# A change to a kernel

A Trainium2 kernel in Tile. Each change is traced through the code before it is run; then its result is given, and at the end why.

## The inputs

From the reference program:

~~~python
D_MODEL = 1024
BATCH = 1
SEQ = 256
DEPTH = 2
HEAD_DIM = 128
MOBA_HEADS = 4
RET_HEADS = 4
MOBA_BLOCK = 256
MOBA_TOPK = 3
MOBA_QCHUNK = 32
RET_CHUNK = 128
CONV_WIDTH = 3
PEER_HEADS = 8
PEER_NKEYS = 128
PEER_NEXPERTS = PEER_NKEYS * PEER_NKEYS
PEER_TOPK = 16
PEER_DKEY = 256
PEER_TOKCHUNK = 128
ROPE_THETA = 10000.0
EPS = 1e-6
N_EVEN = (DEPTH + 1) // 2
N_ODD = DEPTH // 2
MOBA_W = MOBA_HEADS * HEAD_DIM
RET_W = RET_HEADS * HEAD_DIM
EVEN_SPLITS = (MOBA_W, MOBA_W, MOBA_W, RET_W, RET_W, RET_W, RET_W)
EVEN_IN = sum(EVEN_SPLITS)
EVEN_OUT_IN = MOBA_W + RET_W
kernel_name = "moba_retention_shortconv_peer_hybrid"
_drawn_inputs = setup_inputs
def setup_inputs(seed: int = 0) -> dict:
    key = jax.random.key(seed)
    ks = jax.random.split(key, 16)
    f32 = jnp.float32
    nrm = lambda k, shape, sc: jax.random.normal(k, shape, f32) * sc
    return {
        "x": nrm(ks[0], (BATCH, SEQ, D_MODEL), 1.0),
        "norm_mix": 1.0 + nrm(ks[1], (DEPTH, D_MODEL), 0.02),
        "norm_ffn": 1.0 + nrm(ks[2], (DEPTH, D_MODEL), 0.02),
        "even_w_in": nrm(ks[3], (N_EVEN, D_MODEL, EVEN_IN), D_MODEL ** -0.5),
        "even_w_out": nrm(ks[4], (N_EVEN, EVEN_OUT_IN, D_MODEL), EVEN_OUT_IN ** -0.5),
        "odd_w_in": nrm(ks[5], (N_ODD, D_MODEL, 3 * D_MODEL), D_MODEL ** -0.5),
        "odd_conv": nrm(ks[6], (N_ODD, CONV_WIDTH, D_MODEL), CONV_WIDTH ** -0.5),
        "odd_w_out": nrm(ks[7], (N_ODD, D_MODEL, D_MODEL), D_MODEL ** -0.5),
        "peer_w_q": nrm(ks[8], (DEPTH, D_MODEL, PEER_HEADS * PEER_DKEY), D_MODEL ** -0.5),
        "peer_sub_keys": nrm(ks[9], (DEPTH, PEER_HEADS, 2, PEER_NKEYS, PEER_DKEY // 2), (PEER_DKEY // 2) ** -0.5),
        "peer_u": nrm(ks[10], (DEPTH, PEER_NEXPERTS, D_MODEL), D_MODEL ** -0.5),
        "peer_v": nrm(ks[11], (DEPTH, PEER_NEXPERTS, D_MODEL), 0.1),
        "final_norm": 1.0 + nrm(ks[12], (D_MODEL,), 0.02),
    }
def setup_inputs(seed=0):
    import zlib
    import numpy as np
    out = dict(_drawn_inputs(seed))
    spreads = {}
    factors = {'norm_ffn': 5.115, 'final_norm': 2.886}
    for name, (base, spread) in spreads.items():
        noise = np.random.default_rng([zlib.crc32(name.encode()), seed]).standard_normal(out[name].shape)
        drawn = base * np.exp(spread * noise) if base else spread * noise
        out[name] = __import__('jax').numpy.asarray(drawn.astype(out[name].dtype))
    for name, factor in factors.items():
        out[name] = (out[name] * factor).astype(out[name].dtype)
    return out
~~~

## The kernel

This version passes the check below. Parts that the changes do not touch are left out, as marked.

~~~python
from contextlib import ExitStack
import numpy as np
import concourse.bass as bass
import concourse.tile as tile
from concourse import mybir
from concourse._compat import with_exitstack
F32 = mybir.dt.float32
F32R = mybir.dt.float32r
BF16 = mybir.dt.bfloat16
F16 = mybir.dt.float16
U32 = mybir.dt.uint32
AF = mybir.ActivationFunctionType
OP = mybir.AluOpType
AX = mybir.AxisListType
PSUM = bass.MemoryType.PSUM
P = 128
S = 256
D = 1024
ND = D // P
# ... lines 20 to 24 left out
NK = 128
# ... lines 26 to 31 left out
TG = 96
TD = S - TG
STEPS = TG
SUB = 32
RAW = 8
ROWS = 2
MORE = 4
GT = 4
# ... lines 40 to 53 stand in the diff
C_ST = C_IO + P
# ... lines 55 to 61 stand in the diff
M_DEC = M_MASK + 3 * P
M_N = M_DEC + NH * 3 * P
def shape_constants():
    c = np.zeros((P, C_N), np.float32)
# ... lines 66 to 71 stand in the diff
    m = np.zeros((P, M_N), np.float32)
    half = HD // 2
    inv = (np.float32(10000.0) ** (-np.arange(half, dtype=np.float32) / np.float32(half))).astype(np.float32)
    ang = (np.arange(S, dtype=np.float32)[:, None] * inv[None, :]).astype(np.float32).astype(np.float64)
    cos = np.cos(ang)
    sin = np.sin(ang)
    cc = np.concatenate([cos, cos], axis=1).reshape(2, P, HD)
    ss = np.concatenate([-sin, sin], axis=1).reshape(2, P, HD)
    for th in range(2):
        m[:, M_COS + th * HD:M_COS + (th + 1) * HD] = cc[th]
        m[:, M_SIN + th * HD:M_SIN + (th + 1) * HD] = ss[th]
    idx = np.arange(P)
    diag = np.where(idx[None, :] <= idx[:, None], 0.0, -1.0e30)
    m[:, M_MASK:M_MASK + P] = diag
    m[:, M_MASK + 2 * P:M_MASK + 3 * P] = diag
    for h in range(NH):
        lg = np.log(1.0 - 2.0 ** (-5.0 - h))
        d0 = idx[None, :] - idx[:, None]
        dg = np.where(d0 >= 0, np.exp(lg * np.maximum(d0, 0)), 0.0) * SCALE
        off = np.exp(lg * (d0 + P)) * SCALE
# ... lines 92 to 96 left out
class Stream:
    SPLIT = 2
    def __init__(self, ctx, tc, srcs):
        self.nc = tc.nc
        self.srcs = srcs
        self.raw_pool = ctx.enter_context(tc.tile_pool(name="wraw", bufs=RAW))
        self.hi_pool = ctx.enter_context(tc.tile_pool(name="whi", bufs=3))
        self.lo_pool = ctx.enter_context(tc.tile_pool(name="wlo", bufs=3))
        self.more = None
        self.end = 0
        self.raw = {}
        self.part = {}
        self.nl = 0
        self.ns = 0
        self.nu = 0
    def _load(self):
        i = self.nl
        self.nl += 1
        t = self.raw_pool.tile([P, D], F32, tag="raw", name=f"raw{i}")
        src = self.srcs[i]
        (self.nc.scalar if len(src) > 2 and src[2] else self.nc.sync).dma_start(t, src[0])
        self.raw[i] = t
    def whole(self, i):
        return self.srcs[i][1] is None
    def _split(self):
        i = self.ns
        self.ns += 1
# ... lines 124 to 130 stand in the diff
        eng = self.nc.gpsimd if self.srcs[i][1] else self.nc.vector
        eng.tensor_tensor(lo, t, hi.bitcast(F32), OP.subtract)
        self.part[i] = (hi, lo)
    def deep(self, pool, n, deeper):
        self.more = (pool, pool)
        self.deeper = deeper
        self.end = self.nu + n
    def depth(self):
        return self.SPLIT + (2 if self.ns < self.end else 0)
    def free(self, i):
        return i < 0 or (i < self.nu if self.whole(i) else i < self.ns)
    def ahead(self, extra=0):
        n = len(self.srcs)
        while True:
            if self.nl < n and self.free(self.nl - RAW):
                self._load()
            elif self.ns < min(n, self.nu + extra + self.depth()) and self.ns < self.nl:
# ... lines 148 to 150 left out
    def loads(self):
        while self.nl < len(self.srcs) and self.free(self.nl - RAW):
            self._load()
    def parts(self):
        self._split()
        self.loads()
    def next(self, ahead=True):
# ... lines 158 to 164 left out
        return self.part.pop(i)
@with_exitstack
def trunk_kernel(ctx, tc, x, small, cst, mcst, ew_in, ew_out, ow_in, ow_out, wq, keys, pu, pv, pun, gains, out):
# ... lines 168 to 170 left out
    gp = nc.gpsimd
    pe = nc.tensor
    pers = ctx.enter_context(tc.tile_pool(name="pers", bufs=1))
# ... lines 174 to 176 left out
    GORD = [0, 1, 3, 4, 2, 5, 6]
    srcs = []
    for g in GORD:
        srcs += [(ew_in[g * 4 + q], len(srcs) + q not in (0, 1, 2)) for q in range(4)]
    EC = [0, 1, 2, 3, 4, 5, 6, 7]
    srcs += [(ew_out[c], i % 2 == 0 and i < 6) for i, c in enumerate(EC)]
    def peer_srcs(l):
        r = [(wq[l, f], f not in (1, 2)) for f in range(NPAIR)]
        r += [(pu[l, i], None) for i in range(NK) if i not in PRE]
        r += [(pv[l, i], None, i % 2 == 1) for i in range(NK)]
# ... lines 187 to 189 left out
    srcs += [(ow_in[f], i > 1 and i % 2 == 1) for i, f in enumerate(OF)]
    srcs += [(ow_out[c], c % 2 == 0 and c < 6) for c in range(ND)]
    srcs += peer_srcs(1)
    h = pers.tile([P, 2, D], F32, tag="h", name="h")
    C = pers.tile([P, C_N], F32, tag="cst", name="cst")
    G = pers.tile([P, 8 * ND], F32, tag="small", name="small")
    ident = C[:, C_ID:C_ID + P]
    iota = C[:, C_IO:C_IO + P]
    Xb = pers.tile([P, ND, S], BF16, tag="xb", name="xb")
    XF = pers.tile([P, ND, TD], F32, tag="xf", name="xf")
# ... lines 200 to 202 left out
    st = Stream(ctx, tc, srcs)
# ... lines 204 to 213 left out
    def u_tile(A2, Ab, ps=None, ahead=True):
        hi, lo = st.next(ahead)
        if ps is None:
            ps = hid_tile(nm("hid"))
        def one(k, s_):
            pe.matmul(ps[:, :S], hi[:, k * P:(k + 1) * P], A2[:, k, s_, :], start=k == 0 and s_ == 0, stop=False)
# ... lines 220 to 225 left out
    def u_pair(A2, Ab, tail, pss=None):
        ws = [st.next(ahead=False) for _ in range(2)]
        pss = pss or [hid_tile(nm("hid")) for _ in range(2)]
        for k in range(ND):
            for s_ in range(2):
                for (hi, lo), ps in zip(ws, pss):
                    pe.matmul(ps[:, :S], hi[:, k * P:(k + 1) * P], A2[:, k, s_, :], start=k == 0 and s_ == 0,
                              stop=False)
            tail(k)
        for (hi, lo), ps in zip(ws, pss):
# ... lines 236 to 238 left out
    def v_mm(w, part, acc, th, col, first, last):
        hi, lo = w
        ah, al, ab = part
        t = slice(th * P, (th + 1) * P)
        c = slice(col * 512, (col + 1) * 512)
        return [
            lambda: pe.matmul(acc, ah[:, t], hi[:, c], start=first, stop=False),
            lambda: pe.matmul(acc, al[:, t], hi[:, c], start=False, stop=False),
            lambda: pe.matmul(acc, ab[:, t], lo[:, c], start=False, stop=last),
        ]
    def v_phase(n, part, each, norm):
        accs = [acc_tile(i, nm("acc")) for i in range(4)]
        for i in range(n - 2):
            each(i)
            w = st.next()
            p = part(i)
# ... lines 255 to 258 left out
        ws = [st.next(), st.next(ahead=False)]
        st.ahead(0)
        ps = [part(n - 2), part(n - 1)]
        for a in range(4):
            for j in range(2):
                run(v_mm(ws[j], ps[j], accs[a], a // 2, a % 2, False, j == 1))
                if a == 3 and j == 0:
                    norm.amid()
            v.tensor_tensor(h[:, a // 2, (a % 2) * 512:(a % 2 + 1) * 512], accs[a],
                            h[:, a // 2, (a % 2) * 512:(a % 2 + 1) * 512], OP.add)
            norm.done(a, accs[a])
    def rsqrt_of(pool, ssq, n, dim):
        ms = pool.tile([P, n], F32, tag="rs_ms", name=nm("ms"))
        y = pool.tile([P, n], F32, tag="rs_y", name=nm("y"))
        t = pool.tile([P, n], F32, tag="rs_t", name=nm("t"))
        v.tensor_scalar(ms, ssq, 1.0 / dim, EPS, op0=OP.mult, op1=OP.add)
        act.activation(t, ms, AF.Sqrt)
        v.reciprocal(y, t)
        v.tensor_tensor(t, y, y, OP.mult)
        v.tensor_tensor(t, t, ms, OP.mult)
# ... lines 279 to 285 stand in the diff
            pe.matmul(ps[:, :S], Z[:, :P], Z, start=True, stop=True)
    def new_x2():
        xv["x2"] = pers.tile([P, ND, 2, S], F32R, tag="x2", name=nm("x2"))
    class Sums:
        own = False
        def __init__(self):
            self.w = pers.tile([P, 2, 8], F32, tag="nw", name=nm("nw"))
        def table(self):
            act.activation(self.w[:, 0, 6:7], C[:, C_ONE:C_ONE + 1], AF.Sqrt)
        def square(self, a, junk):
            th, ch = a // 2, a % 2
            act.activation(junk, h[:, th, ch * 512:(ch + 1) * 512], AF.Square, accum_out=self.w[:, th, ch:ch + 1])
        def col(self, th, i):
            return self.w[:, th, i:i + 1]
        def scale(self, th):
            return self.col(th, 7)
        def mean0(self, th):
            v.tensor_scalar(self.col(th, 2), self.col(th, 0), 1.0 / D, EPS, op0=OP.mult, op1=OP.add)
        def root(self, th):
            act.activation(self.col(th, 3), self.col(th, 1), AF.Sqrt, scale=1.0 / D, bias=self.col(th, 2))
        def rstd(self, th):
            w = [self.col(th, i) for i in range(8)]
            v.scalar_tensor_tensor(w[5], w[1], 1.0 / D, w[2], op0=OP.mult, op1=OP.add)
            v.reciprocal(w[4], w[3])
            v.scalar_tensor_tensor(w[6], w[4], w[5], w[4], op0=OP.mult, op1=OP.mult)
            v.tensor_scalar(w[6], w[6], -0.5, 1.5, op0=OP.mult, op1=OP.add)
            v.tensor_tensor(w[7], w[4], w[6], OP.mult)
    class Norm(Sums):
        def __init__(self, gi):
            super().__init__()
            self.gi = gi
            self.ps = {}
        def warm(self):
            if self.gi in (1, 3):
                nc.sync.dma_start(XG[:, 1, :], gains[self.gi // 2])
            self.table()
        def turn(self, a):
            th, ch = a // 2, a % 2
            if th == 0:
                for j in range(2):
                    self.ps[ch, j] = acc_tile(j, nm("xt")) if ch else side_tile(nm("xt"))
            for k in range(4):
                kk = ch * 4 + k
                o = (k // 2 * 2 + th) * P
                pe.transpose(self.ps[ch, k % 2][:, o:o + P], h[:, th, kk * P:(kk + 1) * P], ident)
        def parts(self, ch, ks=range(4)):
            x2 = xv["x2"]
            for k in ks:
                kk = ch * 4 + k
                ps = self.ps[ch, k % 2][:, k // 2 * S:(k // 2 + 1) * S]
                gain = G[:, (3 + self.gi) * ND + kk:(3 + self.gi) * ND + kk + 1]
                act.activation(x2[:, kk, 0, :], ps, AF.Copy, scale=gain)
                v.scalar_tensor_tensor(x2[:, kk, 1, :], ps, gain, x2[:, kk, 0, :].bitcast(F32),
                                       op0=OP.mult, op1=OP.subtract)
                if k % 2:
                    gp.tensor_copy(Xb[:, kk - 1:kk + 1, :], x2[:, kk - 1:kk + 1, 0, :].bitcast(F32))
        def done(self, a, junk):
            if a == 1:
                self.turn(0)
            if a < 3:
                self.square(a, junk)
            if a == 1:
                self.mean0(0)
                self.root(0)
            if a == 2:
                self.turn(1)
                self.rstd(0)
                self.mean0(1)
                new_x2()
            if a == 3:
                self.parts(0, (2, 3))
                self.junk = junk
        def amid(self):
            self.turn(2)
            self.parts(0, (0, 1))
        def tail(self, k):
# ... lines 362 to 364 left out
            self.parts(1)
            self.square(3, self.junk)
            self.root(1)
            self.rstd(1)
            st.ahead(0)
        def first(self, junk):
# ... lines 371 to 373 left out
            self.parts(0, (0, 1))
            st._split()
            self.parts(0, (2, 3))
            st._split()
            self.parts(1)
            st._split()
            self.junk = junk
        def late(self, th):
            for a in (2 * th, 2 * th + 1):
                self.square(a, self.junk)
            self.mean0(th)
            self.root(th)
            self.rstd(th)
        def spread(self):
            ps = side_tile(nm("rb"))
            for th in range(2):
                pe.matmul(ps[:, th * P:(th + 1) * P], self.scale(th).to_broadcast([P, P]), ident, start=True, stop=True)
            return ps[:, :S]
        def rows(self):
            x2 = xv["x2"]
            def whole():
                v.tensor_tensor(XF, x2[:, :, 0, TG:].bitcast(F32), x2[:, :, 1, TG:].bitcast(F32), OP.add)
            def scaled():
                ps = self.spread()
                v.tensor_tensor(XF, XF, ps[:, None, TG:].to_broadcast([P, ND, TD]), OP.mult)
            def fetched():
                v.scalar_tensor_tensor(XG[:TG, 0, :], h[:TG, 0, :], self.scale(0)[:TG], XG[:TG, 1, :],
                                       op0=OP.mult, op1=OP.mult)
            def doubled():
                act.copy(XG[:TG, 1, :], XG[:TG, 0, :])
                for q in range(2):
                    gp.dma_start(XG[TG:, q, :], XG[q * SUB:(q + 1) * SUB, 0, :])
            return [fetched, doubled, whole, scaled]
    def back(fq, XT, th, ch):
        for b in range(4):
            pe.transpose(fq[:, b * P:(b + 1) * P], XT[:, ch * 4 + b, th * P:(th + 1) * P], ident)
    class Folded(Norm):
        def begin(self, XT, fold):
            st.parts()
            new_x2()
# ... lines 414 to 424 stand in the diff
        def ready(self, k):
            x2, XT = xv["x2"], self.XT
            gain = G[:, (3 + self.gi) * ND + k:(3 + self.gi) * ND + k + 1]
            act.activation(x2[:, k, 0, :], XT[:, k, :], AF.Copy, scale=gain)
            v.scalar_tensor_tensor(x2[:, k, 1, :], XT[:, k, :], gain, x2[:, k, 0, :].bitcast(F32),
                                   op0=OP.mult, op1=OP.subtract)
            if k % 2:
                gp.tensor_copy(Xb[:, k - 1:k + 1, :], x2[:, k - 1:k + 1, 0, :].bitcast(F32))
        def tail(self, k):
            if k == 1:
                st.parts()
            if k in (3, 7):
                ch = k // 4
                for th in range(2):
                    self.fq[th * 2 + ch] = hid_tile(nm("fq")) if ch else acc_tile(2 + th, nm("fq"))
                    back(self.fq[th * 2 + ch], self.XT, th, ch)
                junk = XF.rearrange("p k t -> p (k t)")[:, :512]
                for th in range(2):
                    act.activation(junk, self.fq[th * 2 + ch], AF.Square, accum_out=self.w[:, th, ch:ch + 1])
                    if ch == 0:
                        self.mean0(th)
                    else:
                        self.root(th)
                        self.rstd(th)
                if ch == 0:
                    self.settle(0, 2)
                else:
                    st.parts()
                    self.settle(1, 3)
                    st.parts()
        def settle(self, *quarters):
            for a in quarters:
# ... lines 457 to 504 stand in the diff
                for th in (1, 0):
                    self.fq[th, ch] = acc_tile(ch * 2 + 1 - th, nm("fq"))
            for th in (1, 0):
                pe.transpose(self.fq[th, ch][:, b % 4 * P:(b % 4 + 1) * P], self.GX[:, b, th * P:(th + 1) * P], ident)
        def sums(self, n):
            if n == 0:
                self.ssq = side_tile(nm("ssq"))
            for th in range(2):
                pe.matmul(self.ssq[:, th:th + 1], self.SQ[:, n, th * P:(th + 1) * P], C[:, C_ONE:C_ONE + 1],
                          start=n + th == 0, stop=n + th == 2, skip_group_check=True)
        def finish(self):
            self.sums(0)
            self.back(ND - 2)
            self.sums(1)
            self.back(ND - 1)
            ms, t, y, z = [self.w[:, :, i] for i in (2, 3, 4, 5)]
            v.tensor_scalar(ms, self.ssq[:, :2], 1.0 / D, EPS, op0=OP.mult, op1=OP.add)
            act.activation(t, ms, AF.Sqrt)
            v.reciprocal(y, t)
            v.tensor_tensor(t, y, y, OP.mult)
# ... lines 525 to 539 stand in the diff
    class Pump:
        def __init__(self):
            self.q = []
            self.credit = 0.0
        def add(self, *fs):
            self.q += [f if isinstance(f, tuple) else (1.0, f) for f in fs]
        def run(self, budget):
            self.credit = min(self.credit + budget, max(2 * budget, 3.0))
            while self.q and self.q[0][0] <= self.credit:
# ... lines 549 to 554 left out
        def flush(self):
            while self.q:
# ... lines 557 to 559 left out
    def split_act(c2, cb, k, src, t, alone=False):
        act.copy(c2[:, k, 0, t], src)
        if alone:
            act.copy(cb[:, k, t], src)
        v.tensor_tensor(c2[:, k, 1, t], src, c2[:, k, 0, t].bitcast(F32), OP.subtract)
        if not alone:
            gp.tensor_copy(cb[:, k, t], c2[:, k, 0, t].bitcast(F32))
    def new_ko(dtype=F32):
        n = NPAIR * NK * (2 if dtype is F16 else 1)
        xv["ko"] = pers.tile([P, n], dtype, tag="ko", name=nm("ko"))
        return xv["ko"]
    def load_keys(l):
        KO = new_ko()
        for c in (slice(0, 4 * NK), slice(4 * NK, NPAIR * NK)):
# ... lines 574 to 580 stand in the diff
            cb = mp.tile([P, ND, S], BF16, tag="cb", name="cbe")
            tr = {n: mp.tile([P, NH, S], F32, tag=f"tr{n}", name=f"tr{n}") for n in (0, 1, 3, 4)}
            nat = {n: mp.tile([P, 2, 512], F32, tag=f"nat{n}", name=f"nat{n}") for n in (2, 5, 6)}
            pT = {}
            def rope(g, gacc, th):
                def f():
                    accs = gacc[g]
                    t1 = mp2.tile([P, NH, HD], F32, tag="rt1", name=nm("rt1"))
                    t2 = mp2.tile([P, NH, HD], F32, tag="rt2", name=nm("rt2"))
# ... lines 590 to 593 left out
                    r = before.scale(th)
# ... lines 595 to 604 left out
            def rope_tr(g, th):
                def f():
                    src = roped.pop((g, th))
                    ps = side_tile(nm("rtr"))
                    for hh in range(NH):
                        pe.transpose(ps[:, hh * P:(hh + 1) * P], src[:, hh, :], ident)
                    act.copy(tr[g][:, :, th * P:(th + 1) * P], ps.rearrange("p (h t) -> p h t", h=NH))
                return f
            probs = {}
            def moba_scores(hh):
                def f():
# ... lines 616 to 619 left out
                    sb = mp2.tile([P, 3 * P], F32, tag="msb", name=nm("msb"), bufs=4)
                    w = mp2.tile([P, 8], F32, tag="mw", name=nm("mw"))
                    v.tensor_tensor(sb, ps[:, :3 * P], M[:, M_MASK:M_MASK + 3 * P], OP.add)
                    rg_ = [slice(0, P), slice(P, 3 * P)]
# ... lines 624 to 626 left out
                    for th in range(2):
                        act.activation(sb[:, rg_[th]], sb[:, rg_[th]], AF.Exp, bias=w[:, 2 + th:3 + th], scale=SCALE,
                                       accum_out=w[:, 4 + th:5 + th])
# ... lines 630 to 634 left out
            def moba_tr(hh):
                def f():
                    sb = probs.pop(hh)
                    ps = side_tile(nm("mt"))
                    for b in range(3):
                        pe.transpose(ps[:, b * P:(b + 1) * P], sb[:, b * P:(b + 1) * P], ident)
                    t = mp.tile([P, 3 * P], F32, tag=f"pT{hh}", name=nm("pT"))
                    act.copy(t, ps[:, :3 * P])
                    pT[hh] = t
                return f
            def moba_av(hh):
                def f():
                    t = pT[hh]
                    c = slice(hh * HD, (hh + 1) * HD)
# ... lines 649 to 667 left out
            def ret_av(hh):
                def f():
# ... lines 670 to 676 left out
                    for th in range(2):
                        j = mp2.tile([P, HD], F32, tag="rj", name=nm("rj"))
                        v.scalar_tensor_tensor(j, ro[:, th, c], 1.0, ro[:, th, c], op0=OP.mult, op1=OP.mult,
                                               accum_out=rss[:, th, hh:hh + 1])
# ... lines 681 to 695 left out
            def evac(g, gacc, fn):
                def f():
                    for th in range(2):
                        if th == 0 and g == 2:
                            v.tensor_scalar(nat[g][:, th, :], gacc[g][th], before.scale(th), None, op0=OP.mult)
                        else:
                            act.activation(nat[g][:, th, :], gacc[g][th], fn, scale=before.scale(th))
# ... lines 703 to 711 left out
            at(23, lambda: act.activation(rss[:, 0, 0:1], C[:, C_ONE:C_ONE + 1], AF.Silu))
            for i, *fs in (
# ... lines 714 to 727 left out
                    (19, rope_tr(4, 0), evac(2, gacc, AF.Copy)),
# ... lines 729 to 731 left out
                    (23, moba_av(3), ret_scores(2), evac(5, gacc, AF.Copy)),
# ... lines 733 to 737 left out
            for n, g in enumerate(GORD):
                gacc[g] = accs = [acc_tile((1 - n % 2) * 2 + th, nm("ea")) for th in range(2)]
                for q in range(4):
                    w = st.next()
                    todo = []
                    for d in range(2):
                        p = (xv["x2"][:, 2 * q + d, 0, :], xv["x2"][:, 2 * q + d, 1, :], Xb[:, 2 * q + d, :])
# ... lines 745 to 753 left out
            def each(i):
                if i == 2:
                    norm.warm()
                run(late.get(i, []))
            def part(i):
                c = EC[i]
                return c2[:, c, 0, :], c2[:, c, 1, :], cb[:, c, :]
            v_phase(ND, part, each, norm)
    def odd_mixer(before, norm):
# ... lines 763 to 769 stand in the diff
                w = [G[:, k * 3 + j:k * 3 + j + 1] for j in range(3)]
                if k == 0:
                    ps, pt = u_pair(xv["x2"], Xb, before.tail, [acc_tile(i, nm("hid")) for i in range(2)])
                    third = u_tile(xv["x2"], Xb, side_tile(nm("hid")), ahead=False)
                    rb = before.spread()
                    act.copy(rs[:, 0], rb)
# ... lines 776 to 780 left out
                else:
                    ps = u_tile(xv["x2"], Xb)
                u = us[k % 2]
                cg = mp2.tile([P, S], F32, tag="cg", name=nm("cg"))
                v.tensor_tensor(cg, ps[:, :S], rs[:, 1], OP.mult)
                ps = u_tile(xv["x2"], Xb) if k else pt
                v.tensor_tensor(u[:, 2:], ps[:, :S], cg, OP.mult)
                if k == 0:
                    st.parts()
                y = mp2.tile([P, S], F32, tag="y", name=nm("y"))
# ... lines 791 to 793 left out
                if k == 0:
                    st.parts()
                ps = u_tile(xv["x2"], Xb, acc_tile(1, nm("hid")) if k == 1 else None) if k else third
# ... lines 797 to 799 left out
                split_act(c2, cb, k, z, slice(0, S))
            def each(i):
                if i == 2:
                    norm.warm()
            v_phase(ND, lambda c: (c2[:, c, 0, :], c2[:, c, 1, :], cb[:, c, :]), each, norm)
    class Gather:
        TOTAL = 2 * STEPS
        def __init__(self, pool):
            few = pool.tile([P, ROWS, D], F32, tag="grow", name=nm("grow"))
            self.rows = [few[:, i, :] for i in range(ROWS)]
            self.acc = [pool.tile([P, D], F32, tag=f"gacc{q}", name=nm("gacc")) for q in range(3)]
            self.hid = pool.tile([P, STEPS], F32, tag="ghid", name=nm("ghid"))
            self.known = 0
            self.rate = 0.0
            self.i = 0
            self.c = 0
            self.credit = 0.0
            self.later = {}
        def widen(self):
            t = pers.tile([P, MORE, D], F32, tag="x2", name=nm("rows"))
            self.rows += [t[:, i, :] for i in range(MORE)]
        def row(self, s_):
            return self.rows[s_] if s_ < ROWS else self.rows[s_ % (ROWS + MORE)]
        def issue(self):
            while (self.i < self.TOTAL and (self.i < self.known or self.known == STEPS)
                   and self.i < self.c + len(self.rows)):
                s_ = self.i
                self.i += 1
                table = pun if s_ < STEPS else pv.rearrange("l i p d -> (l i p) d")
                gp.indirect_dma_start(self.row(s_), None, table,
                                      bass.IndirectOffsetOnAxis(IG[:, 0, s_ % STEPS:s_ % STEPS + 1].bitcast(U32), 0))
        def consume(self):
            s_ = self.c
            r = self.row(s_)
            j = s_ % STEPS
            q = j // SUB
            w = self.hid[:, j:j + 1]
            if s_ < STEPS:
                v.scalar_tensor_tensor(r, r, 1.0, XG[:, q % 2, :], op0=OP.mult, op1=OP.mult, accum_out=w)
                if s_ == SUB - 1:
                    gp.dma_start(XG[TG:, 0, :], XG[2 * SUB:TG, 0, :])
                if j % SUB == SUB - 1:
                    w = self.hid[:, q * SUB:(q + 1) * SUB]
# ... lines 843 to 864 stand in the diff
                self.credit -= 1.0
                self.consume()
                self.issue()
            self.credit = min(self.credit, 3.0)
    def peer(l, before, norm):
        with tc.tile_pool(name=nm("hg"), bufs=1) as hp:
            HG = hp.tile([P, NK, TD], F32, tag="hg", name=nm("hg"))
            flat = HG.rearrange("p i t -> p (i t)")
            off = [SCR]
            def scr(n):
                o = off[0]
                off[0] += n
                assert off[0] <= NK * TD
# ... lines 878 to 880 left out
            hk = NPAIR // 2 * NK
            SC = [[None, scr(hk)] for _ in range(2)]
            first_late = off[0] // TD
            for s_ in SC:
                s_[0] = scr(hk)
            m1, m2 = SC[0][0], SC[1][0]
            def sc(th, f):
                o = f % PH * NK
                return SC[th][f // PH][:, o:o + NK]
# ... lines 890 to 902 left out
            ga = Gather(hp)
# ... lines 904 to 907 left out
            one = p2.tile([P, D // 2], F32, tag="one", name=nm("one"), bufs=1)
            def fetch(i):
                k = PRE[i]
                if k < 11:
                    t = [flat[:, k * D:(k + 1) * D]]
                elif k < 14:
                    t = [ga.acc[k - 11]]
                elif 14 < k < 18:
                    t = [st.hi_pool.tile([P, D], F32R, tag="hi", name=nm("uhi")).bitcast(F32)]
                elif k > 19:
# ... lines 918 to 920 left out
                elif k == 18:
                    t = [Xb.rearrange("p k s -> p (k s)").bitcast(F32)]
                else:
                    n = 1 if k == 14 else 2
                    t = [st.lo_pool.tile([P, D], BF16, tag="lo", name=nm("ulo")).bitcast(F32) for _ in range(n)]
                    t += [one] * (2 - n)
                n = D // len(t)
                for j, p in enumerate(t):
# ... lines 929 to 947 left out
                ps = side_tile(nm("sc"))
# ... lines 949 to 1066 left out
            for f in range(NPAIR):
# ... lines 1068 to 1071 left out
                if f == 1:
                    rows = before.rows()
# ... lines 1074 to 1150 left out
            def dense_u(i):
                if i in PRE:
                    w = there.pop(i)
                else:
                    t = st.next()
                    w = [t[:, k * P:(k + 1) * P] for k in range(ND)]
                ps = acc_tile(i % 4, nm("hid")) if i % 4 < 2 else hid_tile(nm("hid"))
                for k in range(ND):
                    pe.matmul(ps[:, :TD], w[k], XF[:, k, :], start=k == 0, stop=k == ND - 1)
# ... lines 1160 to 1163 left out
            def weight_parts(j, low=True):
                raw = st.raw[first + j]
                whi[j] = st.hi_pool.tile([P, D], F32R, tag="hi", name=nm("vhi"))
                act.copy(whi[j], raw)
                if low:
                    weight_rest(j)
            def weight_rest(j):
                raw = st.raw[first + j]
                wlo[j] = st.lo_pool.tile([P, D], BF16, tag="lo", name=nm("vlo"))
                v.tensor_tensor(wlo[j], raw, whi[j].bitcast(F32), OP.subtract)
            first = st.nu + NK - len(PRE)
            for i in range(NK):
# ... lines 1176 to 1178 left out
                elif early_u:
                    fetch(early_u.pop(0))
                if i == NK - 1:
                    gst["rate"] = 1.0
                    while gst["g"] < NG:
# ... lines 1184 to 1191 left out
                if gst["g"] < 0:
# ... lines 1193 to 1196 left out
                    else:
                        gst["g"] = 0
                        gst["rate"] = NG / (2.0 * (NK - 10 - i))
# ... lines 1200 to 1206 left out
                ga.rate = (0.9 if 8 <= i < 46 else 0.6) if gst["g"] < 0 else (UPTO[l] - ga.c) / (NK - CALM - i) if i < NK - CALM else 0.6
                if i < NK - QUIET:
                    ga.step()
                elif i in (NK - QUIET, NK - QUIET + 2):
                    weight_parts(i - NK + QUIET + 1)
            upool.close()
            vpool = ExitStack()
            vp = vpool.enter_context(tc.tile_pool(name=nm("vp"), bufs=2))
# ... lines 1215 to 1221 stand in the diff
            def run_of(j):
                n = 1
                while j + n in SPL:
                    n += 1
                return n
            def row_parts(j):
# ... lines 1228 to 1230 left out
                act.copy(hs[:, :, 0, :], HG[:, j:j + n, :])
                act.copy(hb, HG[:, j:j + n, :])
# ... lines 1233 to 1241 left out
            def products(b, i, w):
                m = dict(start=i == 0, skip_group_check=True)
                c = slice(b * P, (b + 1) * P)
                if i not in SPL:
                    pe.matmul(vo[b][:, TG:S], w[:, c], HG[:, i, :], stop=i == NK - 1, **m)
                    return
                hi, lo, (hs, hb) = whi[i], wlo[i], hsb[i]
                pe.matmul(vo[b][:, TG:S + TD], hi[:, c], hs, stop=False, **m)
                pe.matmul(vo[b][:, TG:S], lo[:, c], hb, stop=i == NK - 1, **m)
            def carry(i):
                j = i + AHEAD
                if 4 <= j and j in SPL:
                    weight_parts(j, False)
                    if j - 1 not in SPL:
                        row_parts(j)
                if 4 <= j - 1 and j - 1 in SPL:
# ... lines 1258 to 1263 stand in the diff
                    norm.warm()
                m = dict(start=False, stop=False, skip_group_check=True)
# ... lines 1266 to 1272 stand in the diff
                    for b in range(ND):
                        products(b, i, w)
                else:
                    hi, lo, (hs, hb) = whi[i], wlo[i], hsb[i]
                    m = dict(start=i == 0, stop=False, skip_group_check=True)
                    for b in range(ND):
                        pe.matmul(vo[b][:, TG:S + TD], hi[:, b * P:(b + 1) * P], hs, **m)
                    for b in range(ND):
                        pe.matmul(vo[b][:, TG:S], lo[:, b * P:(b + 1) * P], hb, **m)
# ... lines 1282 to 1297 stand in the diff
            ws = [st.next(ahead=False) for _ in range(END)]
            st.loads()
# ... lines 1300 to 1308 stand in the diff
                pend.clear()
                norm.block(b, pend)
            run(pend)
            if last:
                norm.finish()
            vpool.close()
    with tc.manual_schedule():
        norms = [Norm(0)]
        nc.sync.dma_start(G, small)
        nc.sync.dma_start(C[:, :P], cst[:, :P])
        for th in range(2):
            (nc.scalar if th else nc.sync).dma_start(h[:, th, :], x[th])
        nc.sync.dma_start(C[:, P:], cst[:, P:])
        v.memset(Z, 0.0)
        act.activation(norms[0].w[:, 0, 6:7], Z[:, 0:1], AF.Sqrt)
        for _ in range(3):
            st._load()
        busy(24)
        norms[0].first(hid_tile(nm("junk")))
        a = Norm(1)
        even_mixer(norms[0], a)
        b = Folded(2)
# ... lines 1331 to 1337 stand in the diff
    a = {n: np.asarray(t) for n, t in inputs.items()}
    def ct(t):
        return np.ascontiguousarray(t)
    c, m = shape_constants()
    gains = np.stack([a["norm_mix"][0], a["norm_ffn"][0], a["norm_mix"][1], a["norm_ffn"][1], a["final_norm"]])
    conv = a["odd_conv"][0].reshape(3, ND, P).transpose(2, 1, 0).reshape(P, 3 * ND)
    small = np.concatenate([conv] + [gains[i].reshape(ND, P).T for i in range(5)], axis=1)
    arrays = {
        "x": ct(a["x"].reshape(2, P, D)),
        "small": ct(small),
        "cst": c,
        "mcst": m,
        "ew_in": ct(a["even_w_in"][0].reshape(4, 2, P, 7, 512).transpose(3, 0, 2, 1, 4)).reshape(28, P, D),
        "ew_out": ct(a["even_w_out"][0].reshape(ND, P, D)),
        "ow_in": ct(a["odd_w_in"][0].reshape(ND, P, 3 * ND, P).transpose(2, 1, 0, 3)).reshape(3 * ND, P, D),
        "ow_out": ct(a["odd_w_out"][0].reshape(ND, P, D)),
        "wq": ct(a["peer_w_q"].reshape(2, ND, P, NPAIR, P).transpose(0, 3, 2, 1, 4)).reshape(2, NPAIR, P, D),
        "keys": ct(a["peer_sub_keys"].reshape(2, NPAIR, NK, P).transpose(0, 3, 1, 2)).reshape(2, P, NPAIR * NK),
# ... lines 1356 to 1362 stand in the diff
    o = nc.dram_tensor("out", (2, P, D), F32, kind="ExternalOutput").ap()
    with tile.TileContext(nc) as tc:
        trunk_kernel(tc, *args, o)
    r = run_bass_kernel_spmd(nc, [arrays], core_ids=[0])
    return r.results[0]["out"].reshape(1, S, D)
~~~

## The check

Each version is built for the chip and then run in the instruction-level simulator with its race detector on. The run must end, and the outputs must be finite and agree with the reference within bounds. A version can fail by a data race, a semaphore race, a deadlock, NaN or inf, wrong values, a read of memory that it has not written, or a refusal by the build. The simulator fills memory that was never written with NaN and refuses most reads of bytes that still belong to an earlier tile. Tile gives a tile its slot at its first write; tiles of one tag take their slots in the order in which the code first writes them, while other ready work may be reordered; a deadlock over slots is found when the kernel is built.

## Change 1, to the kernel above

~~~diff
--- before.py
+++ after.py
@@ -40,14 +40,14 @@
 UNIT = 2.0 ** 15
 SCR = 11 * D
 UPTO = (112, 110)
-SPL = [i for i in range(NK) if i % 2 or i % 4 == 0 and i > 0]
+END = 3
+SPL = [i for i in range(NK - END) if i % 2 or i % 4 == 0 and i > 0]
 CODE = 64.0
 WHOLE = 1.5 * 2.0 ** 23
 PRE = {5 * k: k for k in range(11)} | {23: 20, 43: 21, 58: 14, 64: 15, 70: 11, 76: 16, 82: 18, 88: 12, 94: 17, 100: 13, 106: 19}
 AHEAD = 3
 QUIET = 4
 CALM = 11
-END = 3
 NG = TD // GT
 C_ID = 0
 C_IO = C_ID + P
@@ -55,7 +55,8 @@
 C_DS = C_ST + TK
 C_IB = C_DS + TK
 C_ONE = C_IB + TK
-C_N = C_ONE + 1
+C_M = C_ONE + 1
+C_N = C_M + 3 * TG
 M_COS = 0
 M_SIN = M_COS + 2 * HD
 M_MASK = M_SIN + 2 * HD
@@ -66,6 +67,11 @@
     c[:, C_ID:C_ID + P] = np.eye(P)
     c[:, C_IO:C_IO + P] = np.arange(P)[None, :]
     c[:, C_ONE] = 1.0
+    for q in range(3):
+        for t in range(TG):
+            c[t, C_M + q * TG + t] = 1.0
+            if t // SUB == q:
+                c[TG + t % SUB, C_M + q * TG + t] = 1.0
     c[:, C_ST:C_ST + TK] = np.array(STARTS)[None, :]
     c[:, C_DS:C_DS + TK] = np.diff(np.array([0] + STARTS))[None, :]
     c[:, C_IB:C_IB + TK] = np.arange(TK)[None, :]
@@ -124,7 +130,7 @@
         if self.whole(i):
             return
         t = self.raw.pop(i)
-        pools = self.more if i < self.end and (self.end - i) % 5 in self.deeper else (self.hi_pool, self.lo_pool)
+        pools = self.more if i < self.end and self.end - i in self.deeper else (self.hi_pool, self.lo_pool)
         hi = pools[0].tile([P, D], F32R, tag="hi", name=f"hi{i}")
         lo = pools[1].tile([P, D], BF16, tag="lo", name=f"lo{i}")
         self.nc.scalar.copy(hi, t)
@@ -279,7 +285,7 @@
         v.tensor_scalar(t, t, -0.5, 1.5, op0=OP.mult, op1=OP.add)
         v.tensor_tensor(y, y, t, OP.mult)
         return y
-    Z = pers.tile([P, S], BF16, tag="z", name="z")
+    Z = Xb[:, 0, :]
     def busy(n):
         ps = hid_tile(nm("busy"))
         for _ in range(n):
@@ -414,11 +420,12 @@
             self.XT = XT
             self.fq = {}
             self.fold = fold
+            st.parts()
         def block(self, b, pend):
             self.fold(b)
             if b:
                 self.ready(b - 1)
-            if b == 3:
+            if b == 5:
                 st.parts()
             if b == ND - 1:
                 self.ready(b)
@@ -457,48 +464,29 @@
                 act.copy(h[:, a // 2, a % 2 * 512:(a % 2 + 1) * 512], self.fq[a])
     class Final(Sums):
         own = True
-        def __init__(self, g):
-            super().__init__()
-            self.g = g
-            self.junk = Xb.rearrange("p k t -> p (k t)")[:, :512]
         def warm(self):
-            nc.sync.dma_start(self.g, gains[2])
             self.table()
-        def fetched(self):
-            rows = slice(0, TG)
-            for ch in range(2):
-                act.activation(self.junk, h[:, 0, ch * 512:(ch + 1) * 512], AF.Square,
-                               accum_out=self.w[:, 0, ch:ch + 1])
-            self.mean0(0)
-            self.root(0)
-            self.rstd(0)
-            v.scalar_tensor_tensor(h[rows, 0, :], h[rows, 0, :], self.scale(0)[rows], self.g[rows],
-                                   op0=OP.mult, op1=OP.mult)
-            nc.sync.dma_start(out[0, rows, :], h[rows, 0, :])
         def begin(self, XT, fold):
             t = pers.tile([P, ND * 2 * S], F32, tag="x2", name=nm("fin"))
             self.GX = t[:, :ND * S].rearrange("p (b t) -> p b t", b=ND)
-            self.put = t[:, ND * S:ND * S + 2 * D // 2].rearrange("p (c d) -> p c d", c=2)
+            self.put = t[:, ND * S:ND * S + D].rearrange("p (c d) -> p c d", c=2)
             self.SQ = t[:, ND * S + D:ND * S + D + 2 * S].rearrange("p (n t) -> p n t", n=2)
-            self.rows = t[:, ND * S + D + 2 * S:ND * S + D + 2 * S + 2 * 256].rearrange("p (c d) -> p c d", c=2)
             self.XT = XT
             self.fold = fold
             self.fq = {}
-            v.memset(self.GX[:, :, :TG], 0.0)
-            v.memset(self.SQ, 1.0)
         def block(self, b, pend):
             self.fold(b)
             self.ready(b)
             if b > 1:
                 pend.append(lambda: self.back(b - 2))
         def ready(self, b):
-            xt = self.XT[:, b, TG:]
+            xt = self.XT[:, b, :]
             gain = G[:, 7 * ND + b:7 * ND + b + 1]
-            sq = self.SQ[:, 1 if b else 0, TG:]
+            sq = self.SQ[:, 1 if b else 0, :]
             act.activation(sq, xt, AF.Square)
-            v.tensor_scalar(self.GX[:, b, TG:], xt, gain, None, op0=OP.mult)
+            v.tensor_scalar(self.GX[:, b, :], xt, gain, None, op0=OP.mult)
             if 0 < b < ND - 1:
-                v.tensor_tensor(self.SQ[:, 0, TG:], self.SQ[:, 0, TG:], sq, OP.add)
+                v.tensor_tensor(self.SQ[:, 0, :], self.SQ[:, 0, :], sq, OP.add)
         def back(self, b):
             ch = b // 4
             if b % 4 == 0:
@@ -525,15 +513,14 @@
             v.tensor_tensor(t, t, ms, OP.mult)
             v.tensor_scalar(t, t, -0.5, 1.5, op0=OP.mult, op1=OP.add)
             v.tensor_tensor(z, y, t, OP.mult)
-            sc = [self.w[:, th, 5:6] for th in range(2)]
-            some = slice(TG, P)
-            act.activation(self.put[:, 0], self.fq[1, 0], AF.Copy, scale=sc[1])
-            nc.scalar.dma_start(out[1, :, :512], self.put[:, 0])
-            v.tensor_scalar(self.put[:, 1], self.fq[1, 1], sc[1], None, op0=OP.mult)
-            nc.sync.dma_start(out[1, :, 512:], self.put[:, 1])
-            act.activation(h[some, 0, :512], self.fq[0, 0][some], AF.Copy, scale=sc[0][some])
-            v.tensor_scalar(h[some, 0, 512:], self.fq[0, 1][some], sc[0][some], None, op0=OP.mult)
-            nc.sync.dma_start(out[0, some, :], h[some, 0, :])
+            for n, (th, ch) in enumerate(((1, 0), (1, 1), (0, 0), (0, 1))):
+                o = self.put[:, ch] if th else h[:, 0, ch * 512:(ch + 1) * 512]
+                sc = self.w[:, th, 5:6]
+                if n % 2:
+                    v.tensor_scalar(o, self.fq[th, ch], sc, None, op0=OP.mult)
+                else:
+                    act.activation(o, self.fq[th, ch], AF.Copy, scale=sc)
+                nc.sync.dma_start(out[th, :, ch * 512:(ch + 1) * 512], o)
     def run(fs):
         for f in fs:
             f()
@@ -574,7 +561,7 @@
             gp.dma_start(KO[:, c], keys[l][:, c])
     def even_mixer(before, norm):
         with tc.tile_pool(name=nm("mix"), bufs=1) as mp, tc.tile_pool(name=nm("mix2"), bufs=2) as mp2:
-            st.deep(mp2, 4 * len(GORD) + ND, (2, 3))
+            st.deep(mp2, 4 * len(GORD) + ND, [k for k in range(40) if k % 5 in (2, 3)])
             M = mp.tile([P, M_N], F32, tag="mcst", name="mcst")
             nc.sync.dma_start(M[:, :M_MASK], mcst[:, :M_MASK])
             c2 = mp.tile([P, ND, 2, S], F32R, tag="c2", name="c2e")
@@ -763,7 +750,7 @@
         with tc.tile_pool(name=nm("mix"), bufs=1) as mp, tc.tile_pool(name=nm("mix2"), bufs=2) as mp2:
             c2 = mp.tile([P, ND, 2, S], F32R, tag="c2", name="c2o")
             cb = mp.tile([P, ND, S], BF16, tag="cb", name="cbo")
-            st.deep(mp2, 4 * ND, (1, 2))
+            st.deep(mp2, 4 * ND, [4 * ND - k for k in (3, 4, 8, 9, 13, 14, 19, 20, 25, 26, 30, 31)])
             rs = mp.tile([P, 2, S], F32, tag="rs", name="rs")
             us = []
             for k in range(ND):
@@ -843,22 +830,12 @@
                     g = IG[:, 1, q * SUB:(q + 1) * SUB]
                     self.later[s_ + 2] = lambda: act.activation(w, w, AF.Gelu)
                     self.later[s_ + 4] = lambda: v.tensor_tensor(w, w, g, OP.mult)
-            elif j == 0:
-                v.tensor_scalar(self.acc[0], r, w, None, op0=OP.mult)
             elif j % SUB == 0:
-                v.scalar_tensor_tensor(self.acc[q][:TG], r[:TG], w[:TG], self.acc[q - 1][:TG], op0=OP.mult, op1=OP.add)
-                v.tensor_scalar(self.acc[q][TG:], r[TG:], w[TG:], None, op0=OP.mult)
-                self.part(q - 1)
+                v.tensor_scalar(self.acc[q], r, w, None, op0=OP.mult)
             else:
                 v.scalar_tensor_tensor(self.acc[q], r, w, self.acc[q], op0=OP.mult, op1=OP.add)
-            if s_ == self.TOTAL - 1:
-                self.part(2)
             self.later.pop(s_, lambda: None)()
             self.c += 1
-        def fold(self, a):
-            v.tensor_tensor(h[:TG, 0, :], self.acc[a][:TG], h[:TG, 0, :], OP.add)
-        def part(self, q):
-            gp.dma_start(self.acc[0][q * SUB:(q + 1) * SUB, :], self.acc[q][TG:, :])
         def step(self):
             self.credit += self.rate
             while self.credit >= 1.0 and self.c < self.i:
@@ -1215,7 +1192,7 @@
             XT = XG.rearrange("p q d -> p (q d)")[:, :ND * S].rearrange("p (b t) -> p b t", b=ND)
             assert ga.c >= STEPS
             last = norm.own
-            ga.rate = (ga.TOTAL - ga.c) / (NK - 8.5)
+            ga.rate = (ga.TOTAL - ga.c) / (NK - 6.5)
             vo = [acc_tile(b, nm("vo")) for b in range(4)]
             vo += [side_tile(nm("vo")) for _ in range(2)] + [hid_tile(nm("vo")) for _ in range(2)]
             halves = new_ko(F32R).rearrange("p (a n) -> p a n", a=2)[:, :, :6 * TD]
@@ -1258,6 +1235,10 @@
                     weight_rest(j - 1)
                     if "rest" in hsb:
                         row_rest()
+            def leave(b, q):
+                pe.matmul(vo[b][:, :TG], ga.acc[q][:, b * P:(b + 1) * P], C[:, C_M + q * TG:C_M + (q + 1) * TG],
+                          start=False, stop=False, skip_group_check=True)
+            sent = 0
             for i in range(NK - END):
                 carry(i)
                 if i == NK - 10:
@@ -1266,7 +1247,7 @@
                 if 16 <= i < 16 + ND:
                     b = i - 16
                     c = slice(b * P, (b + 1) * P)
-                    pe.matmul(vo[b][:, TG:P], h[:, 0, c], ident[:, TG:], **m)
+                    pe.matmul(vo[b][:, :P], h[:, 0, c], ident, **m)
                     pe.matmul(vo[b][:, P:S], h[:, 1, c], ident, **m)
                 w = st.next()
                 if i not in SPL:
@@ -1282,16 +1263,13 @@
                     whi.pop(i), wlo.pop(i), hsb.pop(i)
                 if i > 1:
                     ga.step()
-                if i == NK - 6:
-                    assert ga.c == ga.TOTAL
-                    ga.fold(2)
-                if i == NK - 5:
-                    ga.fold(0)
-                if i == NK - 4 and last:
-                    norm.fetched()
+                while sent < 2 and ga.c > STEPS + (sent + 1) * SUB + 1:
+                    for b in range(ND):
+                        leave(b, sent)
+                    sent += 1
+            assert ga.c == ga.TOTAL and sent == 2
             def fold(b):
-                t = slice(TG if last else 0, S)
-                act.copy(XT[:, b, t], vo[b][:, t])
+                act.copy(XT[:, b, :], vo[b][:, :S])
                 v.tensor_tensor(XT[:, b, TG:], vo[b][:, S:S + TD], XT[:, b, TG:], OP.add)
             for i in range(NK - END, NK):
                 carry(i)
@@ -1300,9 +1278,7 @@
             norm.begin(XT, fold)
             pend = []
             for b in range(ND):
-                if not last:
-                    pe.matmul(vo[b][:, :TG], h[:, 0, b * P:(b + 1) * P], ident[:, :TG], start=False, stop=False,
-                              skip_group_check=True)
+                leave(b, 2)
                 for n, w in enumerate(ws):
                     products(b, NK - END + n, w)
                 run(pend)
@@ -1331,7 +1307,7 @@
         peer(0, a, b)
         a = Norm(3)
         odd_mixer(b, a)
-        peer(1, a, Final(XF.rearrange("p k t -> p (k t)")[:, :D]))
+        peer(1, a, Final())
 def kernel(**inputs):
     import concourse.bacc as bacc
     from concourse.bass_utils import run_bass_kernel_spmd
@@ -1356,7 +1332,7 @@
         "pu": ct(a["peer_u"].reshape(2, NK, P, ND, P).transpose(0, 1, 4, 3, 2)).reshape(2, NK, P, D),
         "pv": ct(a["peer_v"].reshape(2, NK, P, D)),
         "pun": ct(a["peer_u"].reshape(2 * NK * P, D)),
-        "gains": ct(np.broadcast_to(gains[[1, 3, 4], None, :], (3, P, D))),
+        "gains": ct(np.broadcast_to(gains[[1, 3], None, :], (2, P, D))),
     }
     nc = bacc.Bacc("TRN2", target_bir_lowering=False, num_devices=1)
     args = [nc.dram_tensor(n, t.shape, mybir.dt.from_np(t.dtype), kind="ExternalInput").ap() for n, t in arrays.items()]
~~~

### Trace

1. The hunks in order.
 - Constants: `END = 3` moves up and `SPL` stops at 124.
 - `C_M` adds 3*96 = 288 floats per partition to the `cst` tile, and `shape_constants` fills them.
 - `_split`: the deep choice becomes `self.end - i in self.deeper` (pools `hi`/`lo`).
 - `Z` becomes `Xb[:, 0, :]`.
 - `Folded`: a second `st.parts()` in `begin`, and `b == 3` becomes `b == 5`.
 - `Final`: no gain tile, no `fetched`, no memsets. `GX`, `SQ` and the stores cover all 256 tokens.
 - The `deep` calls take lists.
 - `Gather`: `acc[q]` is separate per q, with `part` and `fold` removed.
 - Rate divisor 119.5 becomes 121.5.
 - `leave` adds matmuls into `vo[b][:, :TG]`, and `h` enters through `vo[b][:, :P]`.
 - `fold` copies all of S. `gains` drops to two rows.

2. Selector matrix. For q, row t < 96 has a one at column t. Row 96 + t%32 has a one at column t only where t//32 == q. `leave` therefore yields acc[q][t] for every q, plus acc[t//32][96 + t%32]. The old path chained `acc[q][:TG]` and copied `acc[q][TG:]` onto tokens q*32 to q*32+31, which is the same sum. Rows 0 to 127 of each column are set by `np.zeros` or a one, and `C[:, P:]` is loaded at the start. Operands are [128,128] and [128,96] F32 with output at columns 0 to 95: legal, one bank.

3. Is `acc[q]` whole on all 128 partitions? `v.tensor_scalar(self.acc[q], r, w, ...)` at j = 0, 32, 64 writes every partition, and later j add. Matmul zeros therefore never meet unwritten NaN. acc[1] starts at s_ = 128 and acc[2] at 160. The PRE tiles staged in acc[1], acc[2] are read by dense_u at i = 88 and 100. The printed `UPTO` of 112 or 110, plus at most seven steps at 0.6, stays below 128, so those reads come first in code.

4. Does `leave` fire too soon? sent = 0 needs c > 129; acc[0] is complete at c = 128. sent = 1 needs c > 161; acc[1] is complete at 160. Both close.

5. Does the gather finish? Steps run for i = 2..124, which is 123 steps. The rate is R/121.5, where R = 192 - c. After n = 122 steps credit is at least 1.004R, so the end comes by i = 123. Rate is under 1, so the cap of 3 loses nothing. `issue` follows each `consume`, so c < i holds up to TOTAL. Then `assert ga.c == ga.TOTAL and sent == 2` holds. The last consume precedes `norm.begin`, so the `x2` slot held by the wide rows is released before `new_x2` or `fin` writes.

6. PSUM bits. i = 0 is not in SPL: `start=True` on columns 96..255 clears the bank's bits. The skill page on PSUM says a later matmul without the flag overwrites where a bit is clear and adds where it is set. At i = 16..23, `vo[b][:, :P]` overwrites 0..95 and adds to 96..127. No other start follows. c reaches 130 only after the `h` matmuls of i = 23: even from 116, fourteen more at about 0.63 need 22 steps or so. A `leave` landing earlier would also be right, since no order of overwrite and add loses a term. `leave(b, 2)` comes before `self.fold(b)` reads the bank.

7. Is `h` still right without the old folds? XT takes `vo[b][:, :S]`, now holding h, the gather and the dense part. In `Folded`, `settle` rewrites h from `fq`. Nothing printed reads h in between.

8. Last three experts. 125, 127 leave SPL, so `products` uses `w[:, c]` and `HG[:, i, :]` in F32, whole tiles from `st.next`. At `carry(122)`, j = 125 is outside SPL and `weight_rest(124)` still runs. The final run is 123, 124 with n = 2. The slot arithmetic in `row_parts` is left out; runs of 1 and 3 exist already and the printed copies use n.

9. `Final`. `act.copy(XT[:, b, :])` writes all columns; `ready` writes all of `GX[:, b]` and `SQ`. b = 0 writes SQ 0, b = 1..6 add through SQ 1, and b = 7 stays in SQ 1. `sums` adds both, with start only for n + th = 0. The removed memsets had covered columns that are now computed. Extent: 2048 + 1024 + 512 = 3584 of 4096 floats. The `fq` tiles use acc 0, 1 after blocks 0, 1 are folded, and acc 2, 3 later. In `finish` ACT reads acc 1 and 0 while DVE reads acc 3 and 2: different banks. All four quarters are stored. The gain is `G[:, 7 * ND + b]`, which is gains[4]. `gains[self.gi // 2]` picks rows 0, 1, which remain.

10. `Z` as Xb. `v.memset(Z, 0.0)` writes it before `busy(24)` and before the Sqrt read. `gp.tensor_copy(Xb...)` comes after in code, a write-after-read that Tile tracks. Other `busy` calls, if any, are left out; their result would be junk in any case.

11. Even deep list: end - i is at most 36, and range(40) with %5 in (2, 3) gives the same choices.

12. Odd deep list, relative tiles: 3, 4, 8, 9, 13, 14, 19, 20, 25, 26, 30, 31 are deep (two slots), the rest use three. `begin` splits 0 and 1, b = 5 splits 2, tail(1) splits 3, tail(7) splits 4 and 5. Tiles 0, 1, 2 take slots of `whi` 121, 123, 124, all popped before `begin`, since 125 and 127 are no longer split. That supports the added `st.parts()`.

13. Can tile 5 lock? It takes tile 0's slots. hi0's last read is the k = 7 matmul, before tail(7). lo0 is read after tail(7), so gpsimd waits there. PE's lo0 matmul needs only lo0 and Xb, whose copies are earlier on gpsimd. No cycle. The two `st.parts()` at k = 0 split 6 and 7, whose slots 1 and 2 have their readers issued.

14. Four shallow in a row: 15..18 and 21..24. Depth is 4, so tile 18 may be split around the `next` of tile 14 and waits for tile 15. PE must reach tile 15 without ACT or DVE work queued behind that split. Tile 15's hid slot was tile 13's, read by `v.tensor_tensor(u[:, 2:], ...)`, issued before tile 14. So 15 runs, hi18 and lo18 follow: a stall, no cycle. Tile 24 waits for 21 at the same place in k. Tile 21 takes 16's slot, 19 takes 13's, 27 takes 22's: all already used. The exact lines of `next` are left out, which keeps a small deadlock risk.

15. Raw tiles: `st.loads()` after `ws` reaches tile 7, so each `raw.pop` finds its tile.

16. Space: +1152 bytes for `C_M`, -512 for Z, net +640. Known peer tiles (raw 32768, HG 81920, hi 12288, lo 6144, x2 16384, h, XG and ko 8192 each, XF 5120, Xb 4096, gather 20864, one 2048, cst near 2.4 KB, small 256) give about 209 KB of about 212,800 bytes. The p2 and vp tiles are left out, so the total cannot be formed. This is the main open risk.

17. Weighing. No printed line gives a fault. The riskiest new access is `leave` into columns 0..95 without a start, closed by the start of i = 0 and the `ga.c` thresholds. Next are the four-in-a-row splits, closed by the early read of tile 13's PSUM. Remaining risks are space, then a slot deadlock. The forecast is a pass.

Verdict before the run: it passes the check (chance of passing: 78 in 100).

### Result

The version passed the check. It also gave the right result on a Trainium2 chip.

## Why change 1 passed

A near version deadlocked:

~~~text
DeadlockException: Deadlock detected!
Tile hi319_9139 (needed by I-9141, InstTensorCopy from kernel.py::136) is waiting for a slot of tag 'hi' of pool 'whi' (bufs=3); all of that tag's slots are held by hi316_9073, hi317_9091, hi318_9133.
Tile raw327_9143 (needed by I-9144, InstDMACopy from kernel.py::123) is waiting for a slot of tag 'raw' of pool 'wraw' (bufs=8); all of that tag's slots are held by raw319_8929, raw320_8962, raw321_8998, raw322_9039, raw323_9057, raw324_9077, raw325_9095, raw326_9137.
If the tiles on a line above must be live at the same time, raise bufs= for their tag or give some of them another tag.
  line 1340, in kernel: with tile.TileContext(nc) as tc:
~~~

From that version to this one:

~~~diff
--- before.py
+++ after.py
@@ -131,5 +131,5 @@
             return
         t = self.raw.pop(i)
-        pools = self.more if i < self.end and (self.end - i) % 5 in self.deeper else (self.hi_pool, self.lo_pool)
+        pools = self.more if i < self.end and self.end - i in self.deeper else (self.hi_pool, self.lo_pool)
         hi = pools[0].tile([P, D], F32R, tag="hi", name=f"hi{i}")
         lo = pools[1].tile([P, D], BF16, tag="lo", name=f"lo{i}")
@@ -562,5 +562,5 @@
     def even_mixer(before, norm):
         with tc.tile_pool(name=nm("mix"), bufs=1) as mp, tc.tile_pool(name=nm("mix2"), bufs=2) as mp2:
-            st.deep(mp2, 4 * len(GORD) + ND, (2, 3))
+            st.deep(mp2, 4 * len(GORD) + ND, [k for k in range(40) if k % 5 in (2, 3)])
             M = mp.tile([P, M_N], F32, tag="mcst", name="mcst")
             nc.sync.dma_start(M[:, :M_MASK], mcst[:, :M_MASK])
@@ -751,5 +751,5 @@
             c2 = mp.tile([P, ND, 2, S], F32R, tag="c2", name="c2o")
             cb = mp.tile([P, ND, S], BF16, tag="cb", name="cbo")
-            st.deep(mp2, 4 * ND, (3, 4))
+            st.deep(mp2, 4 * ND, [4 * ND - k for k in (3, 4, 8, 9, 13, 14, 19, 20, 25, 26, 30, 31)])
             rs = mp.tile([P, 2, S], F32, tag="rs", name="rs")
             us = []
~~~

The tight spot is the hand-over from the odd mixer to the second `peer`. In `v_phase`, `ws = [st.next(), st.next(ahead=False)]` takes the mixer's last two tiles, and by the end of the `st.ahead(0)` that follows two more tiles have been split, before any matmul of `ws` is issued. Counted from `srcs`, the mixer holds tiles 286 to 317, so the extra two are 318 and 319.

The near version's `(3, 4)` with `% 5` puts relative tiles 30 and 31 in the shallow pool. Then hi316, hi317, hi318 fill `whi`, and hi319 needs hi316's slot: exactly the holders in the message. The copy of hi319 is issued, on ACT, ahead of hi316's last readers, which are matmuls. Likely cycle: `lo319` blocks the vector engine, so the `h` additions wait, the transposes of `turn(0)` wait, and the later matmuls on hi316 stand behind them on the tensor engine. raw327 waits only because raw319 is unsplit.

The new list ends in `30, 31`, so 316 and 317 use `mp2`. Then hi318 and hi319 take the slots of 313 and 314, already read. The passing kernel's `(1, 2)` also made 30 and 31 deep. The list keeps that while making 3 and 4 deep behind three early shallow splits. The rule comes from the code and the message: a split must not need a slot whose last reader waits for work queued behind that split.

The trace in hindsight. The forecast was right. Steps 12 to 14 carried it: they counted the slots of the odd list and closed tiles 5, 18, 21, 24 and 27. They stopped inside the mixer and never followed the `st.next()` and `st.ahead(0)` calls at its end, by which tiles 318 and 319 are split and where the near version locked, so the main risk was left unclosed. Step 14 leaned on the unprinted lines of `next`, step 10 on unseen `busy` calls, and step 16 could not total the space. The result settles the space and slot doubts for this build. The trace named no actual fault.

To carry over. When a change re-deals prefetched tiles between a deep and a shallow pool, count the slots across the phase's end too: list the tiles split ahead there, and check that each slot's last reader is issued before the split that needs it, or waits for nothing queued behind that split.
